# A change to a kernel

A Trainium2 kernel in Tile. Each change is traced through the code before it is run; then its result is given, and at the end why.

## The inputs

From the reference program:

~~~python
D_MODEL = 1024
BATCH = 1
SEQ = 512
DEPTH = 2
CHUNK = 64
N_META = 16
N_HEADS_A = 8
HEAD_DIM = 64
D_A = N_HEADS_A * HEAD_DIM
N_IDX_HEADS = 8
IDX_DIM = HEAD_DIM
TOPK_MAX = 256
POOL_WINDOWS = (2, 4, 8, 16)
N_POOL_GROUPS = len(POOL_WINDOWS)
D_B = D_MODEL // 2
POOL_GROUP_DIM = D_B // N_POOL_GROUPS
Q_BLOCK = 128
ROPE_THETA = 10000.0
EPS = 1e-6
NEG_INF = -1e30
IN_WIDTHS = (D_A, HEAD_DIM, HEAD_DIM, D_A, D_B, D_B, N_IDX_HEADS * IDX_DIM, IDX_DIM, N_IDX_HEADS, 2 * D_MODEL)
D_IN = sum(IN_WIDTHS)
kernel_name = 'hybrid_dsa_pool_gated_block'
_drawn_inputs = setup_inputs
def setup_inputs(seed: int = 0) -> dict:
    key = jax.random.key(seed)
    ks = jax.random.split(key, 12)
    def nrm(k, shape, scale):
        return scale * jax.random.normal(k, shape, jnp.float32)
    return {
        'x': nrm(ks[0], (BATCH, SEQ, D_MODEL), 1.0),
        'meta_tokens': nrm(ks[1], (N_META, D_MODEL), 1.0),
        'norm_gain': 1.0 + nrm(ks[2], (DEPTH, D_MODEL), 0.05),
        'w_in': nrm(ks[3], (DEPTH, D_MODEL, D_IN), D_MODEL ** -0.5),
        'q_norm_gain': 1.0 + nrm(ks[4], (DEPTH, HEAD_DIM), 0.05),
        'k_norm_gain': 1.0 + nrm(ks[5], (DEPTH, HEAD_DIM), 0.05),
        'pool_w': nrm(ks[6], (DEPTH, N_POOL_GROUPS, POOL_GROUP_DIM, POOL_GROUP_DIM), POOL_GROUP_DIM ** -0.5),
        'pool_b': nrm(ks[7], (DEPTH, D_B), 0.02),
        'pool_scale': 1.0 + nrm(ks[8], (DEPTH, D_B), 0.1),
        'w_branch_a': nrm(ks[9], (DEPTH, D_A, D_MODEL), D_A ** -0.5),
        'w_branch_b': nrm(ks[10], (DEPTH, D_B, D_MODEL), D_B ** -0.5),
        'w_out': nrm(ks[11], (DEPTH, D_MODEL, D_MODEL), D_MODEL ** -0.5),
    }
def setup_inputs(seed=0):
    import zlib
    import numpy as np
    out = dict(_drawn_inputs(seed))
    spreads = {}
    factors = {'q_norm_gain': 8.0, 'k_norm_gain': 8.0, 'pool_b': 6.016}
    for name, (base, spread) in spreads.items():
        noise = np.random.default_rng([zlib.crc32(name.encode()), seed]).standard_normal(out[name].shape)
        drawn = base * np.exp(spread * noise) if base else spread * noise
        out[name] = jnp.asarray(drawn.astype(out[name].dtype))
    for name, factor in factors.items():
        out[name] = (out[name] * factor).astype(out[name].dtype)
    return out
~~~

## The kernel

This version passes the check below. Parts that the changes do not touch are left out, as marked.

~~~python
from collections import deque
from contextlib import ExitStack, nullcontext
import concourse.bass as bass
import concourse.tile as tile
from concourse import mybir
from concourse._compat import with_exitstack
F32 = mybir.dt.float32
F32R = mybir.dt.float32r
AF = mybir.ActivationFunctionType
OP = mybir.AluOpType
AX = mybir.AxisListType
D = 1024
KT = D // 128
T = 528
NM = 16
NH = 8
HD = 64
EPS = 1e-6
BIG = 1e30
TAKEN = -3e38
IDX_SCALE = (NH ** -0.5) * (HD ** -0.5)
TOK = [(0, 16), (16, 128), (144, 128), (272, 128), (400, 128)]
HB = 272
NCOL = 968
LB = 6
PB = 4
R_ATT = (1.95, 1.7)
FULL = 1.0
# ... lines 29 to 35 stand in the diff
QN = 2
R_IDX = 3
UF = 2
QI = 3
LEAD = 5
NK = [144, 272, 400, 528]
KPARTS = [[(0, 144)], [(0, 272)], [(0, 400)], [(0, 272), (272, 256)]]
KV = 200
class Metered:
    def __init__(self, engine, cost):
        self.engine, self.cost, self.us = engine, cost, 0.0
    def __getattr__(self, name):
# ... lines 48 to 70 left out
def tile_block(ctx: ExitStack, tc: tile.TileContext, x, meta, w_in, pool_w, w_a, w_b, w_out, rows, hgain, c_tab, out):
    nc = tc.nc
    act, gp = nc.scalar, nc.gpsimd
    pe, dve = Metered(nc.tensor, pe_cost), Metered(nc.vector, dve_cost)
    one = ctx.enter_context(tc.tile_pool(name="one", bufs=1))
    wpool = ctx.enter_context(tc.tile_pool(name="wpool", bufs=2))
    tmp = ctx.enter_context(tc.tile_pool(name="tmp", bufs=2))
# ... lines 78 to 82 left out
    def bank(tag, dt=F32):
        return psum.tile([128, 512], dt, tag=tag, name=tag, bufs=BANKS[tag])
# ... lines 85 to 89 left out
    for l in range(2):
        wi = w_rows(w_in[l], 0, w_in.shape[2])
        keep |= {len(chunks), len(chunks) + 2}
        chunks.append([(wi[:, :, 2176:2432], 0)])
        plain.add(len(chunks))
        chunks.append([(wi[:, :, 512:640], 0), (wi[:, :, 2688:2816], 128)])
        mb = [3784, 4040, 4296, 4552]
        order = [2432, 1664, 1920, 1408, 1152, 0, 640, 896, 256]
        chunks += [[(wi[:, :, c:c + 256], 0)] for c in order]
# ... lines 99 to 104 left out
    W = {"load": 0, "prep": 0, "use": 0}
    raws, ready = {}, {}
    def w_place():
        c = W["load"]
        W["load"] += 1
        kt = chunks[c][0][0].shape[1]
        raws[c] = [wpool.tile([128, kt // 2, 2048 // kt], F32, tag="raw", name="raw", bufs=4) for s in range(2)]
        return c
    def w_fetch(c, s):
        kt = chunks[c][0][0].shape[1]
        for src, o in chunks[c]:
            nc.sync.dma_start(raws[c][s][:, :, o:o + src.shape[2]], src[:, s * kt // 2:(s + 1) * kt // 2, :])
    def w_load():
        if W["load"] < len(chunks):
            c = w_place()
            for s in range(2):
                w_fetch(c, s)
# ... lines 122 to 129 left out
        return wpool.tile([128, 1024], F32R, tag="w", name="w", bufs=8)
    def w_prep_enqueue(casts_first=False, after=None):
        c = W["prep"]
        if c >= len(chunks):
            return
        W["prep"] += 1
# ... lines 136 to 149 left out
        def high(s):
            his[s] = split(0)
            act.copy(his[s], raws[c][s])
        def low(s):
            dve.tensor_sub(split(1), raws[c][s], f(his[s]))
# ... lines 155 to 157 left out
        def second():
# ... lines 159 to 181 left out
        else:
            prep_q.extend((lambda: high(0), second, lambda: low(1)))
    def mixed_prep(c):
        r0, r1 = raws[c]
        blk = {"a11": r0[:, :, 0:128], "a21": r0[:, :, 128:256], "a12": r1[:, :, 0:128], "a22": r1[:, :, 128:256]}
        src = {"a11": "a11", "a12": "a12", "a22": "a22", "s3": "a11", "s2": "s2", "s1": "a21", "s4": "a12"}
        ops = ready[c]
        def hi(n):
            t = w_tile().rearrange("p (s k e) -> p s k e", s=2, k=4)
            ops[n] = t
            act.copy(t[:, 0], blk[src[n]])
        def lo(n):
            dve.tensor_sub(ops[n][:, 1], blk[src[n]], f(ops[n][:, 0]))
# ... lines 195 to 202 left out
        def i2():
# ... lines 204 to 207 left out
            mix(dve, "a21", "a21", "a22", OP.add)
# ... lines 209 to 223 left out
        def i8():
            lo("a22")
            del raws[c]
            w_load()
# ... lines 228 to 237 left out
    def chunk(ahead=True):
        flush_prep()
        c = W["use"]
        W["use"] += 1
        if ahead:
            w_prep_enqueue()
        return ready.pop(c)
# ... lines 245 to 248 left out
    def later(fn, n=2):
        pend.append((count[0] + n, fn))
# ... lines 251 to 266 left out
    def group_done():
        count[0] += 1
        due = [p for p in pend if p[0] <= count[0]]
        for p in due:
            pend.remove(p)
        for p in due:
            p[1]()
        if prep_q and hold[0]:
            hold[0] -= 1
            prep_one()
        half_done()
        spare[0] += FULL * (pe.us - seen[0]) - (dve.us - seen[1])
        spare[0] = min(spare[0], CAP)
        seen[0], seen[1] = pe.us, dve.us
        while spare[0] > 0 and sel:
            before = dve.us
            try:
                next(sel[0])
            except StopIteration:
                sel.popleft()
            spare[0] -= dve.us - before
        seen[1] = dve.us
    def flush():
        while pend:
            pend.popleft()[1]()
    def drain():
        while fill:
            pump()
    consts = one.tile([128, NCOL], F32, name="consts")
    par = one.tile([32, 128], F32, name="par")
    start = one.tile([128, 2, D], F32, tag="D", name="start")
    junk, mt = start[:, 0, :], start[:16, 1, :]
    dma = nc.sync.dma_start
# ... lines 300 to 308 stand in the diff
                      c_tab[64:, 328:].rearrange("p (s t d) -> p s t d", s=2, t=5)[:, :, 1, :])
# ... lines 310 to 317 stand in the diff
    dve.tensor_copy(idle[:, :256], f(idle[:, :256]))
    def spin(n):
        ps = bank("d")
# ... lines 321 to 339 stand in the diff
    hmask = consts[:, 320:328]
    ctab = consts[:, 328:648].rearrange("p (t d) -> p t d", t=5)
    stab = consts[:, 648:968].rearrange("p (t d) -> p t d", t=5)
# ... lines 343 to 349 stand in the diff
    dram = ctx.enter_context(tc.tile_pool(name="dram", bufs=1, space=bass.MemoryType.DRAM))
    KK = one.tile([128, 2, T], F32R, name="KK")
    KI = {}
    V = one.tile([128, 4, 64], F32, name="V")
    VM = one.tile([16, 64], F32, name="VM")
    wab = one.tile([128, 3, NH], F32, name="wab")
    wsg = one.tile([128, 3, NH], F32, name="wsg")
    Cg = one.tile([128, 5, 64], F32, name="Cg")
    Sg = one.tile([128, 5, 64], F32, name="Sg")
    BV = one.tile([128, 4, 2, 64], F32, name="BV")
    RQ = one.tile([128, 4, NH], F32, name="RQ")
    qm = one.tile([128, NH, 16], F32R, name="qm")
    NR = one.tile([128, 4, NH], F32, name="NR")
    def small(n, name):
        return tmp.tile([128, n], F32, tag=f"sm{n}", name=name, bufs=6)
    def sheet(n, name):
        if n > HB:
            return tmp.tile([128, 544], F32, tag="L", name=name, bufs=LB)
        return tmp.tile([128, HB], F32, tag="tt", name=name, bufs=6)
    def tables(l, keys):
        if keys:
            gk = tmp.tile([128, 64], F32, tag="gk", name="gk", bufs=1)
            gp.tensor_scalar(gk, gains[:, 1, l], -0.125, None, op0=OP.mult)
        g = gk if keys else gains[:, 0, l]
        def bc(g):
            return g[:, None, :].to_broadcast([128, 5, 64])
        def sw(g):
            return g.rearrange("p (a d) -> p a d", a=2)[:, None, ::-1, :].to_broadcast([128, 5, 2, 32])
        s4 = stab.rearrange("p t (a d) -> p t a d", a=2)
        gp.tensor_tensor(Cg, ctab, bc(g), op=OP.mult)
        gp.tensor_tensor(Sg.rearrange("p t (a d) -> p t a d", a=2), s4, sw(g), op=OP.mult)
    def inv_rms(o, i, eng=gp):
        half = mhalf[:o.shape[0], :1].to_broadcast(list(o.shape))
        if i is not None:
            eng.tensor_scalar(o, i, EPS, None, op0=OP.add)
        return gp.tensor_tensor(o, o, half, op=OP.pow).ins
    hhi = one.tile([128, KT, T], F32R, name="hhi")
    hlo = one.tile([128, KT, T], F32R, name="hlo")
    H = hhi, hlo
    NF = [None]
    NM = []
    def norm_cols(l, rstd, tiles):
        a, b = TOK[tiles[0]][0], sum(TOK[tiles[-1]])
        rb = bank("a")
        for t in tiles:
            s, m = TOK[t]
            pe.transpose(rb[:, s - a:s - a + m], rstd[:m, t:t + 1].to_broadcast([m, 128]), ident[:m, :m])
        if a == 0:
            NF[0] = [one.tile([128, 4, T], F32, tag=tag, name="nf") for tag in ("Ahi", "Alo")]
        def column(k):
            dve.scalar_tensor_tensor(NF[0][k // 4][:, k % 4, a:b], RES[0][:, k, a:b],
                                     parT[:, l * 8 + k:l * 8 + k + 1], rb[:, :b - a], op0=OP.mult, op1=OP.mult)
        return column
    def norm_half(l, hf, rstd, lag=1, pool=(1, 3, 5, 7), done=False):
        a, n = (0, HB) if hf == 0 else (HB, T - HB)
        column = (lambda k: None) if done else norm_cols(l, rstd, (0, 1, 2) if hf == 0 else (3, 4))
        nf = [NF[0][k // 4][:, k % 4, a:a + n] for k in range(KT)]
        for k in range(KT + lag):
            if k < KT:
                column(k)
                end = act.copy(hhi[:, k, a:a + n], nf[k])
            if k >= lag:
                j = k - lag
                (gp if j in pool else dve).tensor_sub(hlo[:, j, a:a + n], nf[j], f(hhi[:, j, a:a + n]))
        return end.ins
    def by_columns(ps, n, passes):
        for p, (h, w) in enumerate(passes):
            for k in range(KT):
                j = slice(32 * (k % 4), 32 * (k % 4) + 32)
                pe.matmul(ps[j, :n], h(k), w(k), start=p == 0 and k < 4, stop=p == len(passes) - 1 and k >= 4,
                          skip_group_check=True)
    def meta_sum(ps, n, then):
        part = tmp.tile([128, HB], F32, tag="tt", name="part", bufs=6)
        act.copy(part[:, :n], ps[:, :n])
        def add():
            total = bank("a")
            pe.matmul(total[:16, :n], fold[:, :16], part[:, :n], start=True, stop=True)
            then(total)
        later(add, 1)
    def meta_queries(g, raw):
        ps = bank("d")
        by_columns(ps, 256, [(lambda k: NM[k // 4][:, k % 4, :], lambda k: raw[k // 4][:, k % 4, :])])
        dst = qm[:, 4 * g:4 * g + 4, :]
        later(lambda: meta_sum(ps, 256, lambda total: q_post(0, total, True, dst, g)), 1)
    def tok_group(t, w):
        e = 256
        s, m = TOK[t]
        ps = bank("d")
        for h in H:
            for k in range(KT):
                pe.matmul(ps[:m, :e], h[:, k, s:s + m], w[0][k][:, :e], start=k == 0 and h is hhi, stop=False)
                if h is hlo and k == 3:
                    half_done()
        for k in range(KT):
            pe.matmul(ps[:m, :e], hhi[:, k, s:s + m], w[1][k][:, :e], start=False, stop=k == KT - 1)
        return ps
    def plain_mm(ps, t, k, raw):
        s, m = TOK[t]
        pe.matmul(ps[:m, :KV], NF[0][k // 4][:, k % 4, s:s + m], raw[k // 4][:, k % 4, :KV], start=k == 0,
# ... lines 449 to 456 stand in the diff
        return pss
    def plain_group(t, raw):
        ps = bank("d")
        for k in range(KT):
            plain_mm(ps, t, k, raw)
            if k == 3:
                half_done()
        return ps
    def dense(w, mt_, a, n, rhs=H, kt=KT, late=False):
        ps = bank("d")
        c = slice(mt_ * 128, (mt_ + 1) * 128)
        steps = [(w[0], r, k) for k in range(kt) for r in rhs] + [(w[1], rhs[0], k) for k in range(kt)]
        if late:
            steps.sort(key=lambda e: e[2] == kt - 1 if late == "k" else e[1] is rhs[1])
        parts = max(n * kt // 1024, 1)
        for e, (ww, r, k) in enumerate(steps):
            pe.matmul(ps[:, :n], ww[k][:, c], r[:, k, a:a + n], start=e == 0, stop=e == len(steps) - 1)
            if (e + 1) % (len(steps) // parts) == 0 and e + 1 < len(steps):
                (group_done if (e + 1) * 4 // len(steps) == 2 and parts == 4 else half_done)()
        return ps
    def swapped(ap, h):
        return ap.rearrange("p (h a d) -> p h a d", h=h, a=2)[:, :, ::-1, :]
    def kv_post(l, t, ps):
        s, m = TOK[t]
        p2 = ps[:m, :256].rearrange("p (g c) -> p g c", g=2)[:, :, 0:64]
# ... lines 482 to 490 stand in the diff
        for g, (C, S) in enumerate(((Cg, Sg), (ctab, stab))):
            dve.tensor_tensor(v1[:, g], p2[:, g], C[:m, t], op=OP.mult)
            dve.tensor_tensor(t2[:m, 64 * g:64 * g + 64].rearrange("p (a d) -> p a d", a=2),
# ... lines 494 to 508 stand in the diff
                for h in range(NH):
                    dve.tensor_scalar(BV[:, h // 2, h % 2, :], rp[:, :64], hmask[:, h:h + 1], None, op0=OP.mult)
            later(meta_values, 3)
        gp.tensor_tensor(t1[:m, :128], t1[:m, :128], t2[:m, :128], op=OP.add)
        ks = tmp.tile([128, 4, 128], F32R, tag="P", name="ks", bufs=PB)
# ... lines 514 to 520 stand in the diff
        def trans():
            tp = bank("a", F32R)
            for j in range(4):
                pe.transpose(tp[:, j * 128:j * 128 + m], ks[:m, j, :], identr[:m, :m])
            t4 = f(tp).rearrange("p (g j c) -> p g j c", g=2, j=2)
            act.copy(KK[:, :, s:s + m], t4[:, 0, :, :m])
            act.copy(KI[0][:, :, s:s + m], t4[:, 1, :, :m])
        later(second, 1)
        later(third, 2)
        later(trans, 4)
    def q_post(t, ps, normed, dst, g=0):
        s, m = TOK[t]
        p3 = ps[:m, :256].rearrange("p (h d) -> p h d", h=4)
        t1 = tmp.tile([128, HB], F32, tag="tt", name="t1", bufs=6)
        t2 = tmp.tile([128, HB], F32, tag="tt", name="t2", bufs=6)
        v1 = t1[:m, :256].rearrange("p (h d) -> p h d", h=4)
        C, S = (Cg[:m, t], Sg[:m, t]) if normed else (ctab[:m, t], stab[:m, t])
        dve.tensor_tensor(v1, p3, C[:, None, :].to_broadcast([m, 4, 64]), op=OP.mult)
        dve.tensor_tensor(t2[:m, :256].rearrange("p (h a d) -> p h a d", h=4, a=2), swapped(ps[:m, :256], 4),
                          S.rearrange("p (a d) -> p a d", a=2)[:, None, :, :].to_broadcast([m, 4, 2, 32]), op=OP.mult)
        if normed:
            sq = tmp.tile([128, HB], F32, tag="tt", name="sq", bufs=6)
            act.activation(sq[:m, :256], ps[:m, :256], AF.Square, scale=HD ** -0.5)
            ss = small(4, "ss4")
            rq = small(4, "rq")
        def norms():
            dve.tensor_reduce(ss[:m], sq[:m, :256].rearrange("p (h d) -> p h d", h=4), axis=AX.X, op=OP.add)
            inv_rms(rq[:m] if t == 0 else RQ[:, t - 1, 4 * g:4 * g + 4], ss[:m], dve)
        if normed and t == 0:
            norms()
        gp.tensor_tensor(t1[:m, :256], t1[:m, :256], t2[:m, :256], op=OP.add)
# ... lines 552 to 555 left out
        def second():
            if normed and t == 0:
                dve.tensor_tensor(v1, v1, rq[:m, :, None].to_broadcast([m, 4, 64]), op=OP.mult)
            act.copy(qs[:m, :, 0:64], v1)
            if normed and t:
                norms()
        def third():
            dve.tensor_sub(qs[:m, :, 64:128], v1, f(qs[:m, :, 0:64]))
        def trans():
            tp = bank("a", F32R)
            for h in range(4):
                pe.transpose(tp[:, h * 128:h * 128 + m], qs[:m, h, :], identr[:m, :m])
            act.copy(dst, f(tp).rearrange("p (h c) -> p h c", h=4)[:, :, :m])
        later(second, 1)
        later(third, QN if normed else QI)
        later(trans, QN + 1 if normed else QI + 1)
    SC = {}
    def index_steps(i, g, qS):
        n = NK[i]
        for hh in range(4):
            h = 4 * g + hh
            r = tmp.tile([128, 544], F32, tag="L", name="r", bufs=LB)
            for o, w in KPARTS[i]:
                ps = bank("a")
# ... lines 580 to 582 left out
                act.activation(r[:, o:o + e], ps[:, :e], AF.Relu, scale=wab[:, i - 1, h:h + 1])
            later(lambda h=h, r=r: accumulate(i, h, r), 1)
            yield
    def accumulate(i, h, r):
        n = NK[i]
        if h == 0:
            SC[i] = tmp.tile([128, n], F32, tag=f"sc{i}", name=f"sc{i}", bufs=1)
            dve.tensor_scalar(SC[i], r[:, :n], wsg[:, i - 1, 0:1], 0.0, op0=OP.mult, op1=OP.add)
        else:
            dve.scalar_tensor_tensor(SC[i], r[:, :n], wsg[:, i - 1, h:h + 1], SC[i], op0=OP.mult, op1=OP.add)
        if h == NH - 1:
            dve.memset(SC[i][0:64, n - 64:n], -BIG)
            if i % 2:
                sel.append(topk_steps([i - 1, i]))
    X0 = {name: one.tile([128, n], F32, name=f"late_{name}") for name, n in (("w", NH), ("abs", 4), ("sign", 4))}
    def late_weights():
        wp = bank("a")
        w4 = X0["w"].rearrange("p (g a b) -> p a g b", g=2, a=2)
        for a in range(2):
            pe.matmul(wp[64 * a:64 * a + 64, :4].rearrange("p (g b) -> p g b", g=2), ident[:, 64:128], w4[:, a],
                      start=True, stop=True)
        act.activation(X0["abs"], wp[:, :4], AF.Abs, scale=IDX_SCALE)
        act.activation(X0["sign"], wp[:, :4], AF.Sign, scale=-1.0)
    def late_queries(g, raw, now):
        ps = bank("d")
        for k in range(KT):
            for a in range(2):
                pe.matmul(ps[64 * a:64 * a + 64, :128], NF[0][k // 4][:, k % 4, 80:144],
                          raw[k // 4][:, k % 4, 128 * a:128 * a + 128], start=k == 0, stop=k == KT - 1,
                          skip_group_check=True)
        def post():
            p3 = ps[:, :128].rearrange("p (h d) -> p h d", h=2)
            t1 = tmp.tile([128, HB], F32, tag="tt", name="t1", bufs=6)
            t2 = tmp.tile([128, HB], F32, tag="tt", name="t2", bufs=6)
            v1 = t1[:, :128].rearrange("p (h d) -> p h d", h=2)
            dve.tensor_tensor(v1, p3, ctab0[:, None, :].to_broadcast([128, 2, 64]), op=OP.mult)
            dve.tensor_tensor(t2[:, :128].rearrange("p (h a d) -> p h a d", h=2, a=2), swapped(ps[:, :128], 2),
                              stab0.rearrange("p (a d) -> p a d", a=2)[:, None, :, :].to_broadcast([128, 2, 2, 32]),
                              op=OP.mult)
            gp.tensor_tensor(t1[:, :128], t1[:, :128], t2[:, :128], op=OP.add)
            qs = tmp.tile([128, 2, 128], F32R, tag="P", name="qs", bufs=PB)
            dst = tmp.tile([128, 2, 128], F32R, tag="B", name="q0", bufs=8)
            def trans():
                tp = bank("a", F32R)
                for b in range(2):
                    pe.transpose(tp[:, b * 128:b * 128 + 128], qs[:, b, :], identr)
                act.copy(dst, f(tp)[:, :256].rearrange("p (h c) -> p h c", h=2))
            later(lambda: act.copy(qs[:, :, 0:64], v1), 1)
            later(lambda: dve.tensor_sub(qs[:, :, 64:128], v1, f(qs[:, :, 0:64])), QI)
            later(trans, QI + 1)
            later(lambda: fill.append(late_scores(g, dst)), FI - 1)
        if now:
            post()
        else:
            later(post, 1)
    def late_scores(g, q):
        n = NK[0]
        for b in range(2):
            r = tmp.tile([128, 544], F32, tag="L", name="r", bufs=LB)
            ps = bank("a")
# ... lines 643 to 645 left out
            act.activation(r[:, n - 1::-1], ps[:, :n], AF.Relu, scale=X0["abs"][:, e:e + 1])
            later(lambda e=e, r=r: late_sum(e, r), 1)
# ... lines 648 to 659 left out
        ps = bank("a")
# ... lines 661 to 684 left out
    def attention(ensure):
# ... lines 686 to 690 left out
                pms[i] = tmp.tile([128, NH, 16], F32, tag="pm", name="pm")
# ... lines 692 to 701 left out
        def soft(u):
# ... lines 703 to 706 left out
            for hh, pi, o, w, ps in st[u]:
# ... lines 708 to 710 left out
                dve.tensor_tensor_reduce(L[hh][:, o:o + e], ps[:, :e], SC[i][:, n - 1::-1] if i == 0 else SC[i][:, o:o + e], 1.0,
                                         3e38 if pi == 0 else mn[:, hh:hh + 1], op0=OP.add, op1=OP.min,
                                         accum_out=mn[:, hh:hh + 1])
            dve.tensor_tensor(mn, mn, RQ[:, i, 2 * j:2 * j + 2], op=OP.mult)
            for hh in range(2):
                h = 2 * j + hh
                act.activation(L[hh][:, :n], L[hh][:, :n], AF.Exp, scale=NR[:, i, h:h + 1], bias=mn[:, hh:hh + 1],
                               accum_out=sm[:, hh:hh + 1])
            st[u] = L, sm
        def scale(u):
# ... lines 721 to 729 left out
        def turn(u):
# ... lines 731 to 733 left out
            for b0 in range(1, i + 2, 2):
                bs = [b for b in (b0, b0 + 1) if b <= i + 1]
                tp = bank("a")
# ... lines 737 to 753 left out
        def meta_turn(i):
            tp = bank("a")
# ... lines 756 to 791 left out
    def meta_attn(qm):
        ps = bank("a")
# ... lines 794 to 806 left out
        tp = bank("a")
# ... lines 808 to 819 left out
    def sums_of_h(l, s0, n2):
        ts_ = one.tile([128, 2, 2, 4, T // 2], F32R, tag="R", name="hsum")
# ... lines 822 to 825 left out
        def sums(g):
# ... lines 827 to 831 left out
            dma(far[:, 0, g], a0)
            act.copy(ts_[:, 1, 0, k, :n2], a1)
            act.copy(ts_[:, 0, 0, k, :n2], b1)
        def lows(g):
            k = slice(2 * g, 2 * g + 2)
            a1, b0, b1 = nf[0][:, k, c1], nf[1][:, k, c0], nf[1][:, k, c1]
            dve.tensor_tensor(b0, b0, b1, op=OP.subtract)
            dma(far[:, 1, g], b0)
            dve.tensor_sub(ts_[:, 1, 1, k, :n2], a1, f(ts_[:, 1, 0, k, :n2]))
            dve.tensor_sub(ts_[:, 0, 1, k, :n2], b1, f(ts_[:, 0, 0, k, :n2]))
        back = {}
        def fetch(w, g):
            if (w, g) == (0, 1):
                back[w, g] = [(slice(k, k + 1), sheet(n2, "hsheet")[:, None, :n2]) for k in (2, 3)]
            else:
                t = tmp.tile([128, T], F32, tag="B", name="hsheet", bufs=8) if w == 0 else sheet(T, "hsheet")
                back[w, g] = [(slice(2 * g, 2 * g + 2), t[:, :2 * n2].rearrange("p (k c) -> p k c", k=2))]
            for k, t in back[w, g]:
                dma(t, far[:, w, g, k.start - 2 * g:k.stop - 2 * g])
        def high(w, g):
            if w == 0 and not t1_:
                t1_.append(one.tile([128, 2, 4, T // 2], F32R, tag="Alo", name="hsum1"))
            for k, t in back[w, g]:
                act.copy(H[0][:, k, c1] if w else t1_[0][:, 0, k, :n2], t)
# ... lines 856 to 867 left out
        operands = {
# ... lines 869 to 872 left out
            "s2": lambda s, k: ts_[:, 0, s, k, :n2],
            "s3": lambda s, k: ts_[:, 1, s, k, :n2],
# ... lines 875 to 877 left out
    ROLES = [(0, 1, 2), (2, 0, 1), (1, 2, 0)]
    NEEDS = {"a11": 1, "a12": 2, "s2": 4, "s1": 5, "s3": 6, "s4": 7, "a22": 8}
    def mix_gates(zb, ta, s0, n2, operands, splits, alos):
        base = popped[0] - progress[W["use"]]
        for q in range(8):
            c = W["use"]
            W["use"] += 1
            ops = ready[c]
            w_prep_enqueue()
            bs = [bank("d") for _ in range(3)]
            U, S, X = (bs[r] for r in ROLES[q % 3])
# ... lines 889 to 897 left out
            def end():
                done[0] += 1
                group_done()
                while prep_q and (popped[0] < base + 9 * q + LEAD + done[0] * 9 // 7 or (q == 7 and done[0] > 4)):
                    prep_one()
            def gate(eh, t, src, in_sheet):
                j = 2 * q + eh
                cs = slice(s0 + t * n2, s0 + (t + 1) * n2)
                if q < 4:
                    th = src if in_sheet else sheet(n2, "th")[:, :n2]
                    act.activation(th, src, AF.Tanh, scale=0.5)
                    d = zb[:, j, cs]
                    later(lambda: dve.scalar_tensor_tensor(d, th, 1.0, d, op0=OP.add, op1=OP.mult), 2)
                else:
                    act.activation(ta[j - KT][:, cs], src, AF.Tanh, scale=0.5)
            def total(eh, t, ps, part):
                o = sheet(n2, "c")[:, :n2]
                dve.tensor_tensor(o, ps[:, :n2], part, op=OP.add)
                gate(eh, t, o, True)
            def out(ps, name):
                o = sheet(n2, name)[:, :n2]
                act.copy(o, ps[:, :n2])
                return o
            if q >= 4:
                for j in (2 * q - KT, 2 * q + 1 - KT):
                    ta[j] = tmp.tile([128, T], F32, tag="B", name="ta", bufs=8)
# ... lines 924 to 926 left out
            product(X, "a12", True)
# ... lines 928 to 930 left out
            total(0, 0, X, p1)
            end()
            product(S, "s1", True)
            p5 = out(S, "p5")
            end()
            if q == 7:
                alos()
            product(U, "s3", False)
            total(1, 1, U, p5)
            end()
            product(S, "s4", False)
            end()
            product(U, "a22", False)
            total(0, 1, S, u)
            gate(1, 0, U[:, :n2], False)
# ... lines 946 to 1002 stand in the diff
    for l in range(2):
        full = [(0, 0, HB, 0), (1, HB, T - HB, 0)]
        halves = full if l == 0 else [(1, 16, T - 16, 0)]
        KI[0] = one.tile([128, 2, T], F32R, tag="C", name="KI")
        kept = dram.tile([128, KT, T], F32, name="kept0") if l == 0 else rows_kept
        def turn_rows(k):
            t = room[0][:, k % 4]
            dve.transpose(t, RES[0][:, k, 16:])
            rows_ = rows_kept.rearrange("(b i) f -> i b f", i=32)
            def leave():
                for a in range(4):
                    dma(rows_[:, :, k * 128 + 32 * a:k * 128 + 32 * a + 32],
                        t[32 * a:32 * a + 32].rearrange("p (b j) -> p b j", j=32))
            later(leave, 1)
        rate[0] = R_IDX
        def index_queries(t, g, w):
            qi = tmp.tile([128, 4, 128], F32R, tag="B", name="qi", bufs=8)
            ps = tok_group(t, w)
# ... lines 1021 to 1034 stand in the diff
        group_done()
        turns = deque(range(4, KT))
# ... lines 1037 to 1046 stand in the diff
            else:
                index_queries(t, 0, w)
            if l and t > 2:
                turn_rows(turns.popleft())
            group_done()
            if (what, t) == ("k", 4):
                del raws[kv]
                w_load()
                w_prep_enqueue(True, halved)
        w = chunk()
        for t in range(1, 5):
            if t == 1:
                late_chunk(1, early_raw + 2)
            else:
                index_queries(t, 1, w)
            for k in (2 * t - 2, 2 * t - 1) if l == 0 else ():
                dma(kept[:, k, :], RES[0][:, k, :])
            group_done()
        s0, n2 = (0, T // 2) if l == 0 else (16, (T - 16) // 2)
        early, late, last_sum, operands = sums_of_h(l, s0, n2)
        def queries(g):
            w = chunk()
            for t in range(1, 5):
                dst = QS[t - 1, g] = tmp.tile([128, 4, 128], F32R, tag="B", name="qq", bufs=8)
                ps = tok_group(t, w)
                later(lambda t=t, ps=ps, dst=dst: q_post(t, ps, True, dst, g), 1)
                group_done()
        tables(l, False)
        sb = one.tile([128, 4, T], F32, tag="D", name="silb")
        for c in range(2):
            w = chunk()
            for mi in range(2):
                j = 2 * c + mi
                for hf, a, n, o in halves:
                    ps = dense(w, mi, a, n)
                    th = sheet(n, "th")
                    act.activation(th[:, :n], ps[:, :n], AF.Tanh, scale=0.5)
                    later(lambda th=th, ps=ps, j=j, a=a, n=n: dve.scalar_tensor_tensor(
                        sb[:, j, a:a + n], th[:, :n], 1.0, ps[:, :n], op0=OP.add, op1=OP.mult), 1)
                    group_done()
                    if hf and early:
# ... lines 1088 to 1090 left out
        mhi = one.tile([128, 4, T], F32R, tag="Ahi", name="mhi")
        mlo = one.tile([128, 4, T], F32R, tag="Alo", name="mlo")
        def finish(j, u, cur):
            dve.scalar_tensor_tensor(cur[:, 16:544], cur[:, 16:544], 1.0 / (2 << j), u[:, 16:544], op0=OP.mult,
                                     op1=OP.subtract)
        def mix(j, u, pj, l=l, pw=pw, sb=sb, mhi=mhi, mlo=mlo, halves=halves):
            b = parT[:, 16 + 4 * l + j:17 + 4 * l + j]
            s = psc[:, 4 * l + j:4 * l + j + 1]
            pss = []
            for hf, a, n, o in halves:
                ps = bank("a")
                pe.matmul(ps[:, :n], pw[:, j, :], pj[:, 16 + a:16 + a + n], start=True, stop=True)
                pss.append(ps)
            def second():
                for (hf, a, n, o), ps in zip(halves, pss):
                    d = sb[:, j, a:a + n]
                    dve.scalar_tensor_tensor(d, ps[:, :n], b, d, op0=OP.add, op1=OP.mult)
                    act.activation(mhi[:, j, a:a + n], d, AF.Copy, scale=s)
            def third():
                for hf, a, n, o in halves:
                    dve.scalar_tensor_tensor(mlo[:, j, a:a + n], sb[:, j, a:a + n], s, f(mhi[:, j, a:a + n]),
                                             op0=OP.mult, op1=OP.subtract)
            later(second, 1)
            later(third, 2)
        drain()
        for c in (1, 0):
            w = chunk()
            for mi in (1, 0):
                j = 2 * c + mi
                u = tmp.tile([128, 544], F32, tag="L", name="u", bufs=LB)
                gp.memset(u[:, 0:16], 0.0)
                for hf, a, n, o in full:
                    ps = dense(w, mi, a, n)
                    act.copy(u[:, 16 + a:16 + a + n], ps[:, :n])
                    group_done()
                cur, other = u, None
                for e in range(j + 1):
# ... lines 1128 to 1130 left out
                    gp.tensor_tensor(nxt[:, lo_:544], cur[:, lo_:544], cur[:, lo_ - d:544 - d], op=OP.add)
                    other = cur if cur is not u else None
                    cur = nxt
                gp.tensor_tensor(cur[:, 16:32], cur[:, 16:32], rect[:, j, :], op=OP.mult)
                later(lambda j=j, u=u, cur=cur: finish(j, u, cur), UF + j // 2)
                later(lambda j=j, u=u, cur=cur: mix(j, u, cur), UF + 1 + j // 2)
        zb = one.tile([128, KT, T], F32, tag="C", name="zb")
        ta = {}
        queries(0)
        sa = one.tile([128, 4, T], F32, tag="D", name="sila")
        SIL["a"] = sa
        for c in range(2):
            w = chunk()
            for mi in range(2):
                j = 2 * c + mi
                for hf, a, n, o in halves:
                    ps = dense(w, mi, a, n)
                    th = sheet(n, "th")
                    act.activation(th[:, :n], ps[:, :n], AF.Tanh, scale=0.5)
                    later(lambda th=th, ps=ps, j=j, a=a, n=n: dve.scalar_tensor_tensor(
                        sa[:, j, a:a + n], th[:, :n], 1.0, ps[:, :n], op0=OP.add, op1=OP.mult), 1)
                    group_done()
# ... lines 1153 to 1163 left out
        fill.append(attend())
# ... lines 1165 to 1199 left out
        for c in range(2):
            w = chunk()
            for mi in range(4):
# ... lines 1203 to 1215 left out
                if c == 0:
                    if mi == 0:
                        RES[0] = one.tile([128, KT, T] if l == 0 else [128, 4, D], F32, tag="R", name="res")
# ... lines 1219 to 1223 left out
        if l == 0:
# ... lines 1225 to 1237 left out
                        t = tmp.tile([128, HB], F32, tag="tt", name="tq", bufs=6)
# ... lines 1239 to 1241 left out
                        t = last[hf] = tmp.tile([128, HB], F32, tag="tt", name="tl", bufs=6)
# ... lines 1243 to 1256 left out
            room[0] = one.tile([128, 4, 512], F32, tag="D", name="turned")
# ... lines 1258 to 1274 left out
            hooks = {0: lambda: stats(1), 1: lambda: norm_half(1, 1, mm, KT)}
# ... lines 1276 to 1288 left out
                    ot = tmp.tile([128, HB], F32, tag="tt", name="ot", bufs=6)
# ... lines 1290 to 1293 left out
_OUT = (1, 512, 1024)
# ... lines 1295 to 1317 left out
def kernel(**inputs):
# ... lines 1319 to 1324 left out
    rows = [np.asarray(inputs[n]).reshape(-1, 128) for n in ('norm_gain', 'pool_b', 'pool_scale')]
    heads = [np.asarray(inputs[n]).reshape(-1) for n in ('q_norm_gain', 'k_norm_gain')]
    given += [("rows", np.concatenate(rows)), ("head_gains", np.concatenate(heads)), ("tables", _tables())]
    for name, a in given:
        arrays[f"in_{name}_dram"] = a
        args.append(nc.dram_tensor(f"in_{name}_dram", a.shape, mybir.dt.from_np(a.dtype), kind="ExternalInput").ap())
    args.append(nc.dram_tensor("out_0_dram", _OUT, F32, kind="ExternalOutput").ap())
# ... lines 1332 to 1335 left out
~~~

## The check

Each version is built for the chip and then run in the instruction-level simulator with its race detector on. The run must end, and the outputs must be finite and agree with the reference within bounds. A version can fail by a data race, a semaphore race, a deadlock, NaN or inf, wrong values, a read of memory that it has not written, or a refusal by the build. The simulator fills memory that was never written with NaN and refuses most reads of bytes that still belong to an earlier tile. Tile gives a tile its slot at its first write; tiles of one tag take their slots in the order in which the code first writes them, while other ready work may be reordered; a deadlock over slots is found when the kernel is built.

## Change 1, to the kernel above

~~~diff
--- before.py
+++ after.py
@@ -29,7 +29,6 @@
 CAP = 1.5
 W0 = 16
 W1 = 4
-W2 = 3
 LAG0 = 2
 LAG2 = 3
 FI = 6
@@ -300,9 +299,8 @@
     xt = one.tile([128, 4, D], F32, tag="C", name="xt")
     dma(consts[:, :128], c_tab[:, :128])
     dma(xt[:, 0, :], x[0, 0:128, :])
-    dma(xt[:, 1, :], x[0, 128:256, :])
+    act.dma_start(par, rows)
     act.dma_start(mt, meta)
-    act.dma_start(par, rows)
     late_tab = one.tile([128, 2, 64], F32, name="late_tab")
     for a in range(2):
         act.dma_start(late_tab[64 * a:64 * a + 64],
@@ -310,8 +308,6 @@
     warm = one.tile([128, 1], F32, name="warm")
     ones = one.tile([128, 1], F32, name="ones")
     dve.memset(ones, 1.0)
-    mhalf = one.tile([128, 1], F32, name="mhalf")
-    dve.memset(mhalf, -0.5)
     act.activation(warm, ones, AF.Exp)
     idle = tmp.tile([128, 544], F32R, tag="L", name="idle", bufs=LB)
     dve.memset(f(idle[:, :256]), 0.0)
@@ -321,19 +317,16 @@
         for _ in range(n):
             pe.matmul(ps[:, :256], idle[:, :128], idle[:, :256], start=True, stop=True)
     spin(W0)
-    roused = one.tile([128, 1], F32, name="roused")
-    gp.tensor_scalar(roused, ones, EPS, None, op0=OP.add)
-    gp.tensor_tensor(roused, roused, mhalf, op=OP.pow)
     gains = one.tile([128, 2, 2, 64], F32, name="gains")
     first, kv = w_place(), w_place()
-    w_fetch(kv, 0)
-    w_fetch(kv, 1)
+    for s in range(2):
+        w_fetch(kv, s)
+    for t in range(1, 4):
+        dma(xt[:, t, :], x[0, t * 128:(t + 1) * 128, :])
     dma(consts[:, 128:], c_tab[:, 128:])
     dma(gains, bass.AP(tensor=hgain.tensor, offset=hgain.offset, ap=[[0, 128], [128, 2], [64, 2], [1, 64]]))
     for s in range(2):
         w_fetch(first, s)
-    for t in range(2, 4):
-        dma(xt[:, t, :], x[0, t * 128:(t + 1) * 128, :])
     ident = consts[:, 0:128]
     rect = consts[:, 128:192].rearrange("p (g c) -> p g c", g=4)
     repl = consts[:16, 192:320]
@@ -343,7 +336,11 @@
     ctab0, stab0 = late_tab[:, 0], late_tab[:, 1]
     identr = one.tile([128, 128], F32R, name="identr")
     act.copy(identr, ident)
+    mhalf = one.tile([128, 1], F32, name="mhalf")
+    dve.memset(mhalf, -0.5)
     parT = one.tile([128, 32], F32, name="parT")
+    rowed = one.tile([128, 6, 5], F32, name="rowed")
+    rk0, rstd, ss0, e0, hr, ir = (rowed[:, i] for i in range(6))
     fold = one.tile([128, 32], F32, name="fold")
     psc = one.tile([128, 8], F32, name="psc")
     RES = [one.tile([128, KT, T], F32, tag="R", name="res")]
@@ -449,8 +446,8 @@
                   stop=k == KT - 1)
     def plain_trio(raw, mid):
         pss = [bank("v"), bank("d"), bank("d")]
-        for t in (1, 2):
-            for k in range(KT):
+        for k in range(KT):
+            for t in (1, 2):
                 plain_mm(pss[t], t, k, raw)
         mid()
         by_columns(pss[0], KV, [(lambda k: NF[0][k // 4][:, k % 4, 0:32], lambda k: raw[k // 4][:, k % 4, :KV])])
@@ -482,9 +479,14 @@
         sq = tmp.tile([128, 64], F32, tag="tt", name="sq", bufs=6)
         ss = small(1, "ss")
         act.activation(sq[:m], ps[:m, 0:64], AF.Square, scale=HD ** -0.5, accum_out=ss[:m])
-        rk = small(1, "rk")
-        with tc.issue_after(first_root[0]) if l == 0 else nullcontext():
+        if l == 0:
+            act.activation(ss[:m], ss[:m], AF.Relu, bias=e0[:m, t:t + 1])
+            gp.tensor_tensor(rk0[:m, t:t + 1], ss[:m], mhalf[:m], op=OP.pow)
+            half, raised, plain_ = hr[:m, t:t + 1], ir[:m, t:t + 1], rstd[:m, t:t + 1]
+        else:
+            rk = small(1, "rk")
             inv_rms(rk[:m], ss[:m])
+            half, raised, plain_ = 0.5, IDX_SCALE, 1.0
         t1 = tmp.tile([128, HB], F32, tag="tt", name="t1", bufs=6)
         t2 = tmp.tile([128, HB], F32, tag="tt", name="t2", bufs=6)
         v1 = t1[:m, :128].rearrange("p (g d) -> p g d", g=2)
@@ -494,15 +496,15 @@
                               p2[:, g].rearrange("p (a d) -> p a d", a=2)[:, ::-1, :],
                               S[:m, t].rearrange("p (a d) -> p a d", a=2), op=OP.mult)
         if t:
-            act.activation(V[:, t - 1, :], ps[:, 64:128], AF.Copy, scale=0.5)
+            act.activation(V[:, t - 1, :], ps[:, 64:128], AF.Copy, scale=half)
             if t == 1:
-                act.copy(X0["w"], ps[:, 192:200])
-                later(late_weights, 3)
+                act.activation(X0["w"], ps[:, 192:200], AF.Copy, scale=plain_)
+                later(late_weights, 1)
             else:
-                act.activation(wab[:, t - 2], ps[:, 192:200], AF.Abs, scale=IDX_SCALE)
+                act.activation(wab[:, t - 2], ps[:, 192:200], AF.Abs, scale=raised)
                 act.activation(wsg[:, t - 2], ps[:, 192:200], AF.Sign)
         else:
-            act.activation(VM, ps[:m, 64:128], AF.Copy, scale=0.5)
+            act.activation(VM, ps[:m, 64:128], AF.Copy, scale=half)
             def meta_values():
                 rp = bank("a")
                 pe.matmul(rp[:, :64], repl, VM, start=True, stop=True)
@@ -514,7 +516,10 @@
         k4 = ks[:m].rearrange("p (g a) (b d) -> p g a b d", g=2, b=2)
         b1 = v1[:, :, None, :].to_broadcast([m, 2, 2, 64])
         def second():
-            dve.tensor_scalar(t1[:m, :64], t1[:m, :64], rk[:m], None, op0=OP.mult)
+            if l == 0:
+                dve.tensor_tensor(v1, v1, rowed[:m, 0:2, t:t + 1].to_broadcast([m, 2, 64]), op=OP.mult)
+            else:
+                dve.tensor_scalar(t1[:m, :64], t1[:m, :64], rk[:m], None, op0=OP.mult)
             act.copy(k4[:, :, 0], b1)
         def third():
             dve.tensor_sub(k4[:, :, 1], b1, f(k4[:, :, 0]))
@@ -946,57 +951,80 @@
             end()
             splits()
             ready.pop(c)
-    ss0 = one.tile([128, 5], F32, name="ss0")
-    rstd = one.tile([128, 5], F32, name="rstd0")
     dve.memset(ss0, 1.0)
-    first_root = [None]
-    def x_half(hf, after=None):
-        a, n = (0, HB) if hf == 0 else (HB, T - HB)
-        ts_ = (0, 1, 2) if hf == 0 else (3, 4)
-        raised = None
-        for t in ts_:
-            s, m = TOK[t]
-            src = mt if t == 0 else xt[:, t - 1, :]
-            if t == 2:
-                dve.tensor_tensor_reduce(RES[0].rearrange("p k t -> p (k t)")[:, :D], src, src, 1.0 / D, 0.0,
-                                         op0=OP.mult, op1=OP.add, accum_out=ss0[:m, t:t + 1])
-            else:
-                with tc.issue_after(after) if after else nullcontext():
-                    squared = act.activation(junk[:m], src, AF.Square, scale=D ** -0.5, accum_out=ss0[:m, t:t + 1]).ins
-        for c in (slice(0, 2), slice(2, 3)) if hf == 0 else (slice(3, 5),):
-            with tc.issue_after(raised) if raised else nullcontext():
-                raised = inv_rms(rstd[:, c], ss0[:, c])
-        first_root[0] = raised
-        for t in (1, 0, 2) if hf == 0 else ts_:
-            s, m = TOK[t]
-            src = mt if t == 0 else xt[:, t - 1, :]
-            kk = KT if t == 0 else 4
-            for k0 in range(0, KT, kk):
-                tp = bank("v" if t == 0 else "a")
-                for k in range(kk):
-                    c = (k0 + k) * 128
-                    pe.transpose(tp[:, k * m:(k + 1) * m], src[:, c:c + 128], ident[:m, :m])
-                with tc.issue_after(squared):
-                    (act.copy if (t, k0) in ((1, 4), (2, 0), (2, 4), (3, 4), (4, 4)) else dve.tensor_copy)(
-                        RES[0][:, k0:k0 + kk, s:s + m], tp[:, :kk * m].rearrange("p (k c) -> p k c", k=kk))
-    x_half(0)
-    tp = bank("d")
-    pe.transpose(tp[:, :32], par, ident[:32, :32])
-    dve.tensor_copy(parT, tp[:, :32])
-    spin(W1)
-    first_tile = norm_cols(0, rstd, (0, 1))
-    spin(W2)
-    second_tile = norm_cols(0, rstd, (2,))
-    for column in (first_tile, second_tile):
+    def x_rows(t):
+        return mt if t == 0 else xt[:, t - 1, :]
+    def x_turn(t):
+        s, m = TOK[t]
+        kk = KT if t == 0 else 4
+        for k0 in range(0, KT, kk):
+            tp = bank("v" if t == 0 else "a")
+            for k in range(kk):
+                c = (k0 + k) * 128
+                pe.transpose(tp[:, k * m:(k + 1) * m], x_rows(t)[:, c:c + 128], ident[:m, :m])
+            (act.copy if k0 else dve.tensor_copy)(
+                RES[0][:, k0:k0 + kk, s:s + m], tp[:, :kk * m].rearrange("p (k c) -> p k c", k=kk))
+    def x_roots(tiles):
+        for t in tiles:
+            m = TOK[t][1]
+            act.activation(junk[:m], x_rows(t), AF.Square, scale=D ** -0.5, accum_out=ss0[:m, t:t + 1])
+        c = slice(tiles[0], tiles[-1] + 1)
+        inv_rms(rstd[:, c], ss0[:, c])
+        gp.tensor_scalar(e0[:, c], ss0[:, c], EPS, EPS * EPS, op0=OP.mult, op1=OP.add)
+    def row_scales(tiles):
+        c = slice(tiles[0], tiles[-1] + 1)
+        dve.tensor_scalar(hr[:, c], rstd[:, c], 0.5, None, op0=OP.mult)
+        dve.tensor_scalar(ir[:, c], rstd[:, c], IDX_SCALE, None, op0=OP.mult)
+    def gained(s):
+        w = raws[kv][s][:, :, :KV]
+        dve.tensor_tensor(w, w, parT[:, 4 * s:4 * s + 4, None].to_broadcast([128, 4, KV]), op=OP.mult)
+    def x_mm(ps, t, ks):
+        s, m = TOK[t]
+        for k in ks:
+            pe.matmul(ps[:m, :KV], RES[0][:, k, s:s + m], raws[kv][k // 4][:, k % 4, :KV], start=k == 0,
+                      stop=k == KT - 1)
+    def first_keys():
+        tp = bank("d")
+        pe.transpose(tp[:, :32], par, ident[:32, :32])
+        dve.tensor_copy(parT, tp[:, :32])
+        x_roots((0, 1))
+        x_turn(1)
+        gained(0)
+        x_turn(0)
+        spin(W1)
+        pss = [None, bank("d"), bank("d")]
+        x_mm(pss[1], 1, range(4))
+        gained(1)
+        column = norm_cols(0, rstd, (0, 1))
         for k in range(KT):
             column(k)
-    halved = norm_half(0, 0, rstd, KT, (), True)
-    for b in range(2):
-        NM.append(tmp.tile([128, 4, 32], F32, tag="pm", name="nm"))
-        act.copy(NM[b], NF[0][b][:, :, 0:32])
-    dve.tensor_scalar(psc, parT[:, 24:32], 0.5, None, op0=OP.mult)
-    dve.tensor_reduce(fold, ident.rearrange("p (j c) -> p c j", j=4), axis=AX.X, op=OP.add)
-    tables(0, True)
+        x_mm(pss[1], 1, range(4, KT))
+        x_roots((2,))
+        x_turn(2)
+        dve.tensor_scalar(psc, parT[:, 24:32], 0.5, None, op0=OP.mult)
+        dve.tensor_reduce(fold, ident.rearrange("p (j c) -> p c j", j=4), axis=AX.X, op=OP.add)
+        pss[0] = bank("v")
+        by_columns(pss[0], KV, [(lambda k: RES[0][:, k, 0:32], lambda k: raws[kv][k // 4][:, k % 4, :KV])])
+        column = norm_cols(0, rstd, (2,))
+        for k in range(4):
+            column(k)
+        x_turn(3)
+        for k in range(4, KT):
+            column(k)
+        x_roots((3, 4))
+        tables(0, True)
+        x_mm(pss[2], 2, range(KT))
+        row_scales((0, 1, 2))
+        halved = norm_half(0, 0, None, KT, (1, 3, 5, 7), True)
+        for b in range(2):
+            NM.append(tmp.tile([128, 4, 32], F32, tag="pm", name="nm"))
+            act.copy(NM[b], NF[0][b][:, :, 0:32])
+        x_turn(4)
+        return pss, halved
+    def x_group(t):
+        ps = bank("d")
+        x_mm(ps, t, range(KT))
+        later(lambda: kv_post(0, t, ps), 2)
     hooks = {0: lambda: None}
     rows_kept = dram.tile([T - 16, D], F32, name="kept1")
     room = [None]
@@ -1021,14 +1049,13 @@
             later(lambda: q_post(t, ps, False, qi), 1)
             later(lambda: fill.append(index_steps(t - 1, g, qi)), FI)
         kv = W["use"] + 1
-        pss = plain_trio(raws[kv], hooks[0])
+        early_raw = W["use"]
         if l == 0:
-            w_prep_enqueue(True)
-        early_raw = W["use"]
-        w = chunk()
-        W["use"] += 1
-        if l == 0:
-            x_half(1, halved)
+            pss, halved = first_keys()
+        else:
+            pss = plain_trio(raws[kv], hooks[0])
+            w = chunk()
+            W["use"] += 1
         for t in (1, 2):
             later(lambda t=t, ps=pss[t]: kv_post(l, t, ps), 1)
         later(lambda ps=pss[0]: meta_sum(ps, KV, lambda total: kv_post(l, 0, total)), 1)
@@ -1037,10 +1064,33 @@
         def late_chunk(g, c, now=False):
             late_queries(g, raws.pop(c), now)
             w_load()
-        late_chunk(0, early_raw, True)
-        halved = norm_half(0, 1, rstd, KT) if l == 0 else hooks[1]()
-        group_done()
-        for what, t in (("q", 2), ("k", 3), ("k", 4), ("q", 3), ("q", 4)):
+        if l == 0:
+            row_scales((3, 4))
+            x_group(3)
+            group_done()
+            w_prep_enqueue(True)
+            w = chunk()
+            W["use"] += 1
+            column = norm_cols(0, rstd, (3, 4))
+            x_group(4)
+            group_done()
+            for k in range(KT):
+                column(k)
+            late_chunk(0, early_raw, True)
+            del raws[kv]
+            w_load()
+            halved = norm_half(0, 1, None, KT, (1, 3, 5, 7), True)
+            group_done()
+            index_queries(2, 0, w)
+            group_done()
+            w_prep_enqueue(True, halved)
+            order = ("q", 3), ("q", 4)
+        else:
+            late_chunk(0, early_raw, True)
+            halved = hooks[1]()
+            group_done()
+            order = ("q", 2), ("k", 3), ("k", 4), ("q", 3), ("q", 4)
+        for what, t in order:
             if what == "k":
                 ps = plain_group(t, raws[kv])
                 later(lambda t=t, ps=ps: kv_post(l, t, ps), 1)
~~~

### Trace

1. The diff in order.
   - `W2` goes.
   - The start DMAs are reordered (`par` before `mt`, `xt` rows 1..3 after the `kv` raws).
   - `mhalf` moves down and `roused` goes.
   - `rowed` [128,6,5] is added, sliced into `rk0, rstd, ss0, e0, hr, ir`.
   - `plain_trio` interleaves t=1,2 over two "d" banks.
   - `kv_post` gets row scales in layer 0 from `e0`, `rk0`, `hr`, `ir`, `rstd`, and `late_weights` comes at 1.
   - `second` multiplies both groups.
   - `x_half` is replaced by `x_turn`, `x_roots`, `row_scales`, `gained`, `x_mm`, `first_keys`, `x_group` (banks a, v, d; tags R, C, D, raw, Ahi/Alo).
   - Layer 0 gets its own schedule before the q/k loop.

2. Algebra. Layer 0 now forms p = x·(gain·w) and leaves out the row factor. `gained(s)` multiplies `raws[kv][s][:, :, :KV]` by `parT[:, 4*s:4*s+4]`; `norm_cols` uses column `l * 8 + k`, so k=0..7 are columns 0..7 and the gain matches. KV=200 covers key 64, value 64, index key 64, weights 8. The true key norm is p·r/sqrt(mean(p²)r²+EPS) with r⁻² = ss0+EPS, hence p/sqrt(mean(p²)+EPS·ss0+EPS²). `e0` is ss0·EPS+EPS·EPS, and Relu(ss+e0) keeps the positive sum. It matches, since `inv_rms(rstd, ss0)` writes only `rstd`.

3. Are the other outputs scaled? `second` multiplies v1 [m,2,64] by `rowed[:m, 0:2, t:t+1]`: row 0 is `rk0` for the keys, row 1 `rstd` for index keys, which have no norm of their own. V takes 0.5·rstd, `X0["w"]` rstd, `wab` IDX_SCALE·rstd; Sign is unaffected by a positive factor. VM takes `hr[:16, 0:1]`. RoPE is linear, so scaling afterwards is equal.

4. First writes of `rowed`. `dve.memset(ss0, 1.0)` fills all 128 rows, so rows 16.. of column 0 are defined. `x_roots` (0,1), (2,), (3,4) fill columns 0..4 of ss0, rstd, e0. `row_scales((0,1,2))` stands in `first_keys` before any `kv_post`; `row_scales((3,4))` before `x_group(3)`. `rk0[:m,t]` is written in `kv_post`, before `second`. `mhalf` is set before the first `inv_rms`. `parT` is written before `gained(0)`, `fold` before `meta_sum`, `Cg` by `tables(0, True)` before `kv_post`. Nothing is read early.

5. Reads of `RES[0]`. `x_mm(pss[1], 1, range(4))` reads columns 16:144, written by `x_turn(1)`. `by_columns` reads 0:32, from `x_turn(0)` (0:16) and `x_turn(1)`. `pss[2]` reads 144:272 after `x_turn(2)`. `x_group(4)` reads 400:528 after `x_turn(4)`, the last call in `first_keys`. `norm_cols(0, rstd, (3, 4))` reads 272:528, all written.

6. PSUM groups. `pss[1]` is opened with k=0..3, then the `rb` transposes run, then k=4..7. Does a start flag in between clear its bits? The Trainium skill's PSUM page says a first matmul clears bits over its own 2 KiB bank and written quadrants. `rb` is in an "a" bank, so the partial sum stays. `plain_trio` opens groups in two distinct "d" tiles, each starting at its own k==0. In `by_columns`, each quadrant has a start at k<4 and then accumulates.

7. Bank slots. `mix_gates` asks for three "d" banks at once, so "d" likely has at least 3. After `first_keys`, `pss[1]`, `pss[2]` are live; the next `group_done` (count 1) runs `kv_post` 1 and 2. x_group(3) is live until count 3, x_group(4) until count 4, and `late_queries` adds one that is read at once. At most two or three are live. "v": `x_turn(0)` is copied out before `pss[0] = bank("v")`. In "a", `rb` for (3,4) stays live over one `group_done`, which writes no other "a" tile.

8. Tag "P", PB=4. ks1, ks2 are first written at count 2 and ks0 at 3; ks3 and the late `qs` at 4. `trans` of ks1 is due at 5. That is five tiles with four slots: does the fifth write wait on something that waits on it? Its slot needs the ks1 transposes, which need `third` (count 3), an "a" bank and `identr`, and `trans` of t=1 writes KI, which needs `xt` free. All `xt` reads stand in `first_keys`. None depends on the late `qs`, so the write only waits while other work proceeds. No cycle follows.

9. Tag "tt", 6 slots: at count 3, t1 of t=0 is held and kv_post(3) takes three; before it t1 of 1 and 2 end in `third`. At count 4, t1 of 3 and late t1 plus three make five. It fits.

10. Is KI written before scores read it? Transposes: t=1,2 at 5, t=0 at 6, t=3 at 7, t=4 at 8. Late scores are appended at 3+5=8 and need keys 0:144, done at 6; the late query transpose is at 7. `index_queries(2)` at count 4 appends at 10, with its query transpose at 9; t=3 appends at 11 and t=4 at 12. All key writes come earlier.

11. `late_weights` at count 2 reads `X0["w"]`, written at count 1, and fills abs/sign before 8.

12. Raw buffers. `first`=0, `kv`=1 fill the four raw slots. `chunk()` flushes the prep of chunk 0 before `late_chunk(0, early_raw, True)` pops it. `raws[kv]` is deleted after `x_group(4)`; no later layer-0 reader needs it un-gained, since `order` there holds only q entries. `w_load` twice gives chunks 2 and 3, then `w_prep_enqueue(True, halved)`. Whether prep skips chunk 1 is in lines left out; the sequence of enqueue calls is as before.

13. `norm_half(0, 0, None, ...)` and the (0,1) one have `done=True`, so `rstd` is unused and every column was issued before. `index_queries(2)` reads H 144:272, ready; q3, q4 follow the second half. NM reads columns 0:32.

14. Legality. ACT Copy with a per-partition scale is the form of `mhi`; bias as a column is the form of Exp. The pow on gp touches SBUF only, and gp has no PSUM operand in the new lines. Removed `issue_after` edges carried issue order only; data edges are Tile's. `first_root` and `W2` have no reader in the printed lines after the change. SBUF growth is about 32 bytes.

15. Forecast. The riskiest access is the fifth "P" tile at count 4, closed by the ks1 transpose depending on nothing behind it; next is the `e0` algebra, closed in step 2. Rounding of index scores shifts slightly, with fp32 products as before, so a top-k flip is a small remaining risk. The version should pass.

Verdict before the run: it passes the check (chance of passing: 85 in 100).

### Result

The version passed the check.

## Why change 1 passed

A near version deadlocked:

~~~text
DeadlockException: Deadlock detected!
Tile raw_673 (needed by I-675, InstDMACopy from kernel.py::115) is waiting for a slot of tag 'raw' (without tag= or offset=, a tile's tag is its name) of pool 'wpool' (bufs=4); all of that tag's slots are held by raw_464, raw_465, raw_468, raw_469.
Tile t2_458 (needed by I-460, InstTensorTensor from kernel.py::50) is waiting for a slot of tag 'tt' of pool 'tmp' (bufs=6); all of that tag's slots are held by t1_316, t1_331, t1_365, t1_379, t1_421, t1_457.
If the tiles on a line above must be live at the same time, raise bufs= for their tag or give some of them another tag.
  line 1383, in kernel: with tile.TileContext(nc) as tc:
~~~

From that version to this one (the hunks that bear on the fault; 8 others are left out):

~~~diff
--- before.py
+++ after.py
@@ -532,6 +531,6 @@
             act.copy(KK[:, :, s:s + m], t4[:, 0, :, :m])
             act.copy(KI[0][:, :, s:s + m], t4[:, 1, :, :m])
-        later(second, 1 if l else 2)
-        later(third, 2 if l else 3)
+        later(second, 1)
+        later(third, 2)
         later(trans, 4)
     def q_post(t, ps, normed, dst, g=0):
@@ -1026,5 +1025,5 @@
         ps = bank("d")
         x_mm(ps, t, range(KT))
-        later(lambda: kv_post(0, t, ps), 1)
+        later(lambda: kv_post(0, t, ps), 2)
     hooks = {0: lambda: None}
     rows_kept = dram.tile([T - 16, D], F32, name="kept1")
~~~

The easiest place to break was tag "tt" (6 slots), because each `kv_post` keeps `t1` until its `third`.

In this version, `later(third, 2)` and `later(lambda: kv_post(0, t, ps), 2)` space these out:
- Count 3 runs the thirds of t=1 and t=2 before `kv_post` of t=3. The `t1` of t=0 plus `sq`, `t1`, `t2` make four.
- The late post then holds the `t1` of t=0 and t=3 plus its own two, again four.
- Count 4 runs the third of t=0, and `kv_post` of t=4 brings the total to five.

The near version had `later(third, 2 if l else 3)` and `later(lambda: kv_post(0, t, ps), 1)`:
- t=1,2 are posted at count 1, t=0,3 at count 2 and t=4 at count 3, while the first thirds are due at 4.
- Five `t1` tiles are live when the late post adds a sixth, and its `t2` has no slot. The message shows exactly that: six `t1` holders and `t2_458` waiting.

The freeing `tensor_sub` calls are traced later, on the same engine as the waiting write. That they stay behind it is likely; the message does not name the pair. The `raw_673` wait is likely a consequence.

The slot limit comes from the message and `bufs=6`. The deadlock was found at build, so nothing reached a chip.

The trace in hindsight. Step 9 decided it: its four tiles at count 3 and five at count 4 recount correctly against six slots. The last step called the fifth "P" tile the riskiest access, but the near run shows "tt" was the tight tag. The pass settles the "P" wait of step 8 and, for the inputs run, the rounding doubt of step 15. Step 12 rested partly on left-out prep lines, and the pass shows no fault there. `half_done` is also left out, so the counts assume it runs none of the postponed work.

To carry over. When a change moves `later` delays or posts several groups close together, list by count which tiles of the shared tag are still held until their last reader, and compare the peak with `bufs`, including any post called at once.
